# A change to a kernel

A Trainium2 kernel in Tile. Each change is traced through the code before it is run; then its result is given, and at the end why.

## The inputs

From the reference program:

~~~python
D_MODEL = 1024
BATCH = 1
SEQ = 256
DEPTH = 1
GDN_HEADS = 4
GDN_DK = 128
GDN_DV = 128
HG_HEADS = 4
HG_DK = 128
HG_DV = 128
GDN_QK = GDN_HEADS * GDN_DK
GDN_V = GDN_HEADS * GDN_DV
HG_K = HG_HEADS * HG_DK
HG_V = HG_HEADS * HG_DV
D_MIX = GDN_V + HG_V
D_IN = 2 * GDN_QK + 2 * GDN_V + 2 * GDN_HEADS + 2 * HG_K + 2 * HG_V
CONV_K = 4
CHUNK = 64
N_EXPERTS = 64
N_GROUPS = 8
TOPK_GROUPS = 4
TOP_K = 8
D_EXPERT = 256
D_SHARED = 256
ROUTE_SCALE = 2.5
MOE_BLOCK = 128
EPS = 1e-6
kernel_name = "hybrid_gdn_hgrn2_moe_adaln"
_drawn_inputs = setup_inputs
def setup_inputs(seed: int = 0) -> dict:
    key = jax.random.key(seed)
    ks = jax.random.split(key, 24)
    f32 = jnp.float32
    nrm = lambda k, s, sc: jax.random.normal(k, s, f32) * sc
    dt = jnp.exp(jax.random.uniform(ks[8], (DEPTH, GDN_HEADS), f32, np.log(1e-3), np.log(1e-1)))
    return {
        "x": nrm(ks[0], (BATCH, SEQ, D_MODEL), 1.0),
        "c": nrm(ks[1], (BATCH, D_MODEL), 1.0),
        "w_ada": nrm(ks[2], (DEPTH, D_MODEL, 6 * D_MODEL), 0.5 * D_MODEL ** -0.5),
        "b_ada": nrm(ks[3], (DEPTH, 6 * D_MODEL), 0.01),
        "norm1_w": 1.0 + nrm(ks[4], (DEPTH, D_MODEL), 0.02),
        "w_in": nrm(ks[5], (DEPTH, D_MODEL, D_IN), D_MODEL ** -0.5),
        "conv_w": nrm(ks[6], (DEPTH, CONV_K, 2 * GDN_QK + GDN_V), CONV_K ** -0.5),
        "gdn_a_log": jnp.log(jax.random.uniform(ks[7], (DEPTH, GDN_HEADS), f32, 1.0, 16.0)),
        "gdn_dt_bias": dt + jnp.log(-jnp.expm1(-dt)),
        "gdn_norm_w": 1.0 + nrm(ks[9], (DEPTH, GDN_DV), 0.02),
        "hg_lb": nrm(ks[10], (DEPTH + 1, HG_K), 0.1),
        "hg_norm_w": 1.0 + nrm(ks[11], (DEPTH, HG_V), 0.02),
        "w_out": nrm(ks[12], (DEPTH, D_MIX, D_MODEL), D_MIX ** -0.5),
        "norm2_w": 1.0 + nrm(ks[13], (DEPTH, D_MODEL), 0.02),
        "w_router": nrm(ks[14], (DEPTH, D_MODEL, N_EXPERTS), D_MODEL ** -0.5),
        "router_bias": nrm(ks[15], (DEPTH, N_EXPERTS), 0.01),
        "w_gate": nrm(ks[16], (DEPTH, N_EXPERTS, D_MODEL, D_EXPERT), D_MODEL ** -0.5),
        "w_up": nrm(ks[17], (DEPTH, N_EXPERTS, D_MODEL, D_EXPERT), D_MODEL ** -0.5),
        "w_down": nrm(ks[18], (DEPTH, N_EXPERTS, D_EXPERT, D_MODEL), D_EXPERT ** -0.5),
        "ws_gate": nrm(ks[19], (DEPTH, D_MODEL, D_SHARED), D_MODEL ** -0.5),
        "ws_up": nrm(ks[20], (DEPTH, D_MODEL, D_SHARED), D_MODEL ** -0.5),
        "ws_down": nrm(ks[21], (DEPTH, D_SHARED, D_MODEL), D_SHARED ** -0.5),
        "final_norm_w": 1.0 + nrm(ks[22], (D_MODEL,), 0.02),
    }
def setup_inputs(seed=0):
    import zlib
    import numpy as np
    out = dict(_drawn_inputs(seed))
    spreads = {}
    factors = {'norm1_w': 3.298,
     'gdn_norm_w': 17.66,
     'hg_lb': 6.28,
     'hg_norm_w': 19.386,
     'final_norm_w': 7.884,
     'norm2_w': 7.533,
     'router_bias': 4.748}
    for name, (base, spread) in spreads.items():
        noise = np.random.default_rng([zlib.crc32(name.encode()), seed]).standard_normal(out[name].shape)
        drawn = base * np.exp(spread * noise) if base else spread * noise
        out[name] = __import__('jax').numpy.asarray(drawn.astype(out[name].dtype))
    for name, factor in factors.items():
        out[name] = (out[name] * factor).astype(out[name].dtype)
    return out
~~~

## The kernel

This version passes the check below. Parts that the changes do not touch are left out, as marked.

~~~python
from contextlib import ExitStack
import concourse.bass as bass
import concourse.tile as tile
from concourse import mybir
from concourse.bass import ds
from concourse.masks import make_identity
from concourse._compat import with_exitstack
F32 = mybir.dt.float32
F32R = mybir.dt.float32r
I32 = mybir.dt.int32
U32 = mybir.dt.uint32
AF = mybir.ActivationFunctionType
ALU = mybir.AluOpType
AX = mybir.AxisListType
PSUM = bass.MemoryType.PSUM
SP = mybir.EngineType.SP
P = 128
T = 256
D = 1024
NE = 64
FE = 256
EPS = 1e-6
BIG = 1.0e30
AHEAD = [36, 38]
UNITS = [5] * 2 + [4] + [3] * 9 + [2] * 16 + [1] * 21
MAIN = len(UNITS)
SLACK = [
# ... lines 28 to 30 left out
SKIPPABLE = 40
NLD = 6
NPAIR, NDOWN = 6, 5
PIECES = ("v", "gA", "f", "i", "qb", "gB")
COLS = {"v": 1024, "gA": 1536, "f": 2056, "i": 2568, "qb": 3080, "gB": 3592}
SEQ = (
# ... lines 37 to 59 left out
ENG = {
# ... lines 61 to 75 left out
BANKS = {
# ... lines 77 to 89 left out
ORDER = [
# ... lines 91 to 93 left out
def plan_groups():
    units = [(NE + k, 0) for k in range(len(AHEAD))] + [(r, i) for r in ORDER for i in range(UNITS[r])]
    groups = [units[k:k + 4] for k in range(0, len(units), 4)]
    assert sorted(ORDER) == list(range(MAIN)) and len(units) % 4 == 0
    loaded = []
    for g in groups:
        loaded += [r for r in dict.fromkeys(r for r, _ in g) if r not in loaded]
        assert all(r in loaded[-min(NPAIR, NDOWN):] for r, _ in g)
    assert max(ORDER[:max(NPAIR, NDOWN)]) < SKIPPABLE
    return groups
ULIST = [u for g in plan_groups() for u in g]
NMAIN = len(ULIST)
ULIST += SLACK
NU = len(ULIST)
assert NMAIN % 4 == 0 and NU % 4 == 0 and NU <= 128
SLOTS = [32 * (r < MAIN and UNITS[r]) for r in range(NE)]
for r, i in SLACK:
    assert SLOTS[r] == 32 * i
    SLOTS[r] += 32
def column_parts(ranks):
    for n in (4, 2):
        if all(len(set(ranks[i:i + n])) == 1 for i in range(0, 4, n)):
            return [(32 * i, 32 * n, ranks[i]) for i in range(0, 4, n)]
    return [(32 * i, 32, ranks[i]) for i in range(4)]
def shape_constants():
    import numpy as np
    c = np.zeros((3, 128), np.float32)
    c[0, :] = NE
    for u, (r, i) in enumerate(ULIST):
        c[0, u] = r
        c[1, u] = 32 * i if r < NE else -32
    c[2, :NE] = SLOTS
    return c
@with_exitstack
def tile_layer(ctx, tc, x, small, rows, w_ada, w_in, w_out, b_ada, gdn_norm_w, hg_norm_w, norm2_w, w_router, router_bias,
               w_gate, w_up, w_down, ws_gate, ws_up, ws_down, final_norm_w, consts, out, dbg=None):
    nc = tc.nc
    V, S, G, TE = nc.vector, nc.scalar, nc.gpsimd, nc.tensor
    SY = nc.sync
    manual = ExitStack()
    manual.enter_context(tc.manual_schedule())
    def bcast_row(ap1d, n, parts=P):
        return bass.AP(tensor=ap1d.tensor, offset=ap1d.offset, ap=[[0, parts], [1, n]])
    cp = ctx.enter_context(tc.tile_pool(name="const", bufs=1))
    ld = ctx.enter_context(tc.tile_pool(name="load", bufs=3))
    sp_ = ctx.enter_context(tc.tile_pool(name="split", bufs=1))
    keep = ctx.enter_context(tc.tile_pool(name="keep", bufs=1))
    mixer = ExitStack()
    early = ExitStack()
    ep = early.enter_context(tc.tile_pool(name="early", bufs=1, side="right"))
    mp = mixer.enter_context(tc.tile_pool(name="mix", bufs=1))
    tmp = mixer.enter_context(tc.tile_pool(name="tmp", bufs=2))
    ps = mixer.enter_context(tc.tile_pool(name="ps", bufs=2, space=PSUM))
    sps = [sp_.tile([P, 2048], F32R, name=f"wps{k}", tag=f"sp{k}") for k in range(2)]
    quarters = [t[:, 1024 * k:1024 * k + 1024].rearrange("p (a j n) -> p a j n", a=2, j=2) for t in sps for k in range(2)]
    nquarter = [0]
    def psum(name, stream):
        return ps.tile([P, 512], F32, name=name, tag=stream)
    smalls = cp.tile([P, 80], F32, name="smalls")
# ... lines 153 to 156 left out
    x_sb = keep.tile([P, 2, D], F32, name="x_sb")
    loads, tiles, issued = [], {}, [0]
    def queue(key, half, src):
        loads.append((key, half, src))
    def issue(upto):
        while issued[0] < min(upto, len(loads)):
            key, half, src = loads[issued[0]]
            if half is None:
                row_loads(key)
            else:
                if key not in tiles:
                    tiles[key] = ld.tile([P, 2, 8, 256], F32, name=f"ld{key}", tag="ld")
                SY.dma_start(out=tiles[key][:, half, :, :].rearrange("p j n -> p (j n)"), in_=src)
            issued[0] += 1
    def take(key, half, shape=None):
        n = next(n for n, l in enumerate(loads) if l[:2] == (key, half))
        issue(n + NLD)
        return half is not None and tiles[key][:, half, :, :]
    SY.dma_start(out=x_sb, in_=x[0].rearrange("(b p) d -> p b d", p=P))
    NROW = 80
    prow = tmp.tile([NROW, P], F32, name="prow", tag="a0")
    S.dma_start(out=prow, in_=rows)
    cact = cp.tile([P, 8], F32, name="cact")
    S.activation(cact, ctile, AF.Silu)
    gnw = mp.tile([P, P], F32, name="gnw")
    hnw = mp.tile([P, 512], F32, name="hnw")
    g2bc = keep.tile([P, D], F32, name="g2bc")
    g1bc, sh2bc, a2bc = (mp.tile([P, D], F32, name=f"modbc{i}") for i in range(3))
    cst = keep.tile([P, 3, P], F32, name="cst")
    wr = keep.tile([P, 8, NE], F32, name="wr")
    rb = keep.tile([P, NE], F32, name="rb")
    def row_loads(n):
        if n < 4:
            v, t = ((2, g1bc), (4, a2bc), (3, sh2bc), (5, g2bc))[n]
            SY.dma_start(out=t, in_=bcast_row(b_ada[0, 1024 * v:1024 * v + 1024], D))
        elif n == 4:
            SY.dma_start(out=gnw, in_=bcast_row(gdn_norm_w[0], P))
            SY.dma_start(out=hnw, in_=bcast_row(hg_norm_w[0], 512))
            SY.dma_start(out=wr, in_=w_router[0].rearrange("(p j) e -> p j e", j=8))
            SY.dma_start(out=rb, in_=bcast_row(router_bias[0], NE))
            SY.dma_start(out=cst, in_=bass.AP(tensor=consts.tensor, offset=0, ap=[[0, P], [P, 3], [1, P]]))
# ... lines 198 to 217 left out
    ident = cp.tile([P, P], F32, name="ident")
    make_identity(nc, ident)
    ones = cp.tile([P, P], F32, name="ones")
    V.memset(ones, 1.0)
    epsc = cp.tile([P, 2], F32, name="epsc")
    V.memset(epsc, EPS)
    gt = tmp.tile([P, P], F32, name="gt", tag="a0")
    G.affine_select(out=gt, in_=ones, pattern=[[-1, P]], compare_op=ALU.is_gt, fill=0.0, base=0, channel_multiplier=1)
    onesr = mp.tile([P, 2, P], F32R, name="onesr")
    G.tensor_copy(onesr[:, 0, :], ones)
    G.tensor_copy(onesr[:, 1, :], gt)
    lex = cp.tile([P, P], F32, name="lex")
    G.affine_select(out=lex, in_=ones, pattern=[[1, P]], compare_op=ALU.is_ge, fill=0.0, base=0, channel_multiplier=-1)
    ecol = cp.tile([NE, 1], F32, name="ecol")
    G.iota(ecol, pattern=[[0, 1]], base=0, channel_multiplier=1, allow_small_or_imprecise_dtypes=True)
    erow = cp.tile([P, NE], F32, name="erow")
    G.iota(erow, pattern=[[1, NE]], base=0, channel_multiplier=0, allow_small_or_imprecise_dtypes=True)
    places = cp.tile([NE, len(AHEAD)], F32, name="places")
    for k, r in enumerate(AHEAD):
        G.memset(places[:, k:k + 1], r + 1.0)
    levs = mp.tile([P, 5, P], F32, name="levs", tag="w2")
# ... lines 239 to 244 left out
        G.affine_select(out=v, in_=o, pattern=[[-2 * h, nb], [0, h]], compare_op=ALU.is_ge, fill=0.0, base=0, channel_multiplier=1)
        G.affine_select(out=v, in_=v, pattern=[[2 * h, nb], [0, h]], compare_op=ALU.is_gt, fill=0.0, base=h, channel_multiplier=-1)
    lev32 = mp.tile([P, 5, 32], F32, name="lev32")
    ident32 = mp.tile([P, 32], F32, name="ident32")
    bd32 = mp.tile([P, P], F32, name="bd32")
    G.memset(bd32, 0.0)
    for c in range(4):
# ... lines 252 to 254 left out
        G.memset(bd32[ts, ts], 1.0)
    def rstd(t, ss, n):
        root = S.activation(t, ss, AF.Sqrt, bias=epsc[:, 0:1], scale=1.0 / n)
        return root.ins, V.reciprocal(t, t).ins
    def engine(name, default):
        return {"V": V, "G": G, "S": S}[ENG.get(name, default)]
    def bank(name, default):
        return psum(name, BANKS.get(name, default))
    PAIRS = ((0, 0), (0, 1), (1, 0))
    two = lambda t: t.rearrange("p (i n) -> p i n", i=2)
    crep = tmp.tile([P, 8, 32], F32, name="crep", tag="a0")
    rx = cp.tile([P, 2], F32, name="rx")
    xn = mp.tile([P, 2, D], F32, name="xn", tag="kv8")
    xnT = mp.tile([P, 8, T], F32, name="xnT", tag="fk")
    pcol = cp.tile([P, NROW], F32, name="pcol")
    n1col = pcol[:, 0:8]
    convcol = pcol[:, 8:56]
    lbm = cp.tile([P, 4], F32, name="lbm")
    lbe = cp.tile([P, 8], F32, name="lbe")
    lb = cp.tile([P, 4], F32, name="lb")
    omlb = cp.tile([P, 4], F32, name="omlb")
    aexp = cp.tile([P, 4], F32, name="aexp")
    pick = cp.tile([P, 2], F32, name="pick")
# ... lines 278 to 280 left out
    cols = cp.tile([P, 8, 2], F32, name="cols")
    acol = cp.tile([P, 8], F32, name="acol")
    hT = mp.tile([P, 2, 8, T], F32R, name="hT", tag="B16")
    def first_norm():
        V.tensor_copy(crep, cact.unsqueeze(2).to_broadcast([P, 8, 32]))
        junk = [mp.tile([P, D], F32, name=f"junk{b}", tag=("bv", "dec")[b]) for b in range(2)]
        S.activation(junk[0], x_sb[:, 0, :], AF.Square, accum_out=rx[:, 0:1])
        V.scalar_tensor_tensor(junk[1], x_sb[:, 1, :], 1.0, x_sb[:, 1, :], op0=ALU.mult, op1=ALU.mult, accum_out=rx[:, 1:2])
        yield
        S.activation(rx, rx, AF.Sqrt, bias=epsc[:, 0:1], scale=1.0 / D)
        V.reciprocal(rx, rx)
        for b in range(2):
            V.tensor_scalar(xn[:, b, :], x_sb[:, b, :], rx[:, b:b + 1], None, op0=ALU.mult)
    def x_cols(j2):
        pt = bank(f"xT{j2}", "pm")
        for jj in range(2):
            for b in range(2):
                TE.transpose(pt[:, jj * T + b * P:jj * T + b * P + P], xn[:, b, (2 * j2 + jj) * P:(2 * j2 + jj) * P + P], ident)
        yield
        (V.tensor_copy if j2 % 2 else S.copy)(xnT[:, 2 * j2:2 * j2 + 2, :], pt.rearrange("p (j t) -> p j t", t=T))
# ... lines 301 to 316 left out
    def ada(q):
# ... lines 318 to 324 left out
        pmc = tmp.tile([P, 256], F32, name=f"pmc{q}", tag="cacc")
# ... lines 326 to 334 left out
    def h_cols(j):
        S.activation(hT[:, 0, j, :], xnT[:, j, :], AF.Identity, scale=acol[:, j:j + 1], bias=cols[:, j, 0:1])
        hf = tmp.tile([P, T], F32, name=f"hf{j}", tag="xp")
        V.tensor_scalar(hf, xnT[:, j, :], acol[:, j:j + 1], cols[:, j, 0:1], op0=ALU.mult, op1=ALU.add)
        yield
        engine(f"h{j}", "GV"[j % 2]).tensor_tensor(hT[:, 1, j, :], hf, hT[:, 0, j, :].bitcast(F32), op=ALU.subtract)
    ws, pqk = {}, []
    def w_parts(j):
        t = take(f"W{j // 4}", j // 2 % 2).rearrange("p j n -> p (j n)").rearrange("p (j n) -> p j n", j=2)
        if j in (3, 7):
            hi, lo = (ep.tile([P, 1024], F32R, name=f"spw{j}{n}", tag=tag) for n, tag in enumerate(("attT", "LT")))
        else:
            if j == 2:
                w = mp.tile([P, 2, 1024], F32R, name="spw2", tag="kv8")
# ... lines 349 to 355 left out
    def first_columns(j):
        if not pqk:
            pqk.extend(psum(f"pqk{i}", "pj" if i < 2 else "pB") for i in range(4))
        for k in range(3):
            for m in range(8):
                TE.matmul(pqk[m // 2][:, (m % 2) * T:(m % 2) * T + T], lhsT=ws[j][PAIRS[k][0]][:, m * P:m * P + P], rhs=hT[:, PAIRS[k][1], j, :],
                          start=(m % 2 == 0 and j == 0 and k == 0), stop=(m % 2 == 1 and j == 7 and k == 2), skip_group_check=True)
            yield
    parts, pieces = {}, {}
    def into_parts(key, t, q, into=None):
        if into is None:
            into = quarters[nquarter[0] % 4]
            nquarter[0] += 1
        hi, lo = (into[:, a, :, :] for a in range(2))
        S.copy(hi, t[:, 2 * q:2 * q + 2, :])
        engine(f"s_{key}{q}", "GGVG"[q]).tensor_tensor(lo, t[:, 2 * q:2 * q + 2, :], hi.bitcast(F32), op=ALU.subtract)
        parts[key, q] = hi, lo
    def split(name):
        t = take(name[:-1], int(name[-1]))
        for q in range(4):
            into_parts(name, t, q)
            yield
# ... lines 378 to 394 left out
    wbs = ep.tile([P, 2, 8, 8], F32R, name="wbs")
    bla = mp.tile([P, 2, 8], F32, name="bla")
    beta_ = lambda b: bla[:, b, 0:4]
    lahl = mp.tile([P, 2, 2, 4], F32R, name="lahl")
    raw = mp.tile([P, 2, 8], F32, name="raw")
    lns = mp.tile([P, 2, 8], F32, name="lns")
    def raw_decays():
# ... lines 402 to 409 left out
        sums = tmp.tile([8, T], F32, name="sums8", tag="cacc")
# ... lines 411 to 420 left out
        S.activation(lns, lns, AF.Exp, scale=-1.0)
        S.activation(lns, lns, AF.Ln, bias=1.0)
# ... lines 423 to 428 left out
    qT = ep.tile([P, 4, T], F32, name="qT")
    kv = []
    def kv_(i):
        if not kv:
            t = mp.tile([P, 8, T], F32, name="kv_", tag="kv8")
            kv.extend((t[:, 0:4, :], t[:, 4:8, :]))
        return kv[i]
    def conv(nm, m):
# ... lines 437 to 441 left out
        xp = tmp.tile([P, 3 + T], F32, name=f"xp{blk}", tag="xp")
        V.memset(xp[:, 0:3], 0.0)
        S.copy(xp[:, 3:3 + T], pj)
        acc = tmp.tile([P, T], F32, name=f"cacc{blk}", tag="cacc")
        S.activation(acc, pj, AF.Copy, scale=convcol[:, 36 + blk:37 + blk])
# ... lines 447 to 451 left out
    nrm = mp.tile([P, 2, 8], F32, name="nrm")
    irn = mp.tile([P, 2, 8], F32, name="irn")
    cs = mp.tile([P, 2, 4], F32, name="cs")
    ncs = mp.tile([P, 2, 4], F32, name="ncs")
    def norms(nm):
# ... lines 457 to 459 left out
        sq = [tmp.tile([P, 512], F32, name=f"sq{o}{h2}", tag="t2", bufs=4) for h2 in range(2)]
# ... lines 461 to 466 left out
        sums = tmp.tile([P, T], F32, name=f"sums{o}", tag="cacc")
# ... lines 468 to 473 left out
        sl = nrm[:, :, o:o + 4]
# ... lines 475 to 483 left out
    def dec_():
        if "dec" not in gd:
            gd["dec"] = mp.tile([P, 4, 384], F32, name="dec", tag="dec")
        return gd["dec"]
    def decay_parts():
        S.activation(bla[:, :, 0:4], bla[:, :, 0:4], AF.Exp)
        yield
        for b in range(2):
            ml.append([tmp.tile([P, 4, P], F32R, name=f"ml{b}{a}", tag="t2", bufs=4) for a in range(2)])
            for a in range(2):
                engine(f"ml{b}{a}", "GV"[a]).tensor_tensor(ml[b][a], lex.unsqueeze(1).to_broadcast([P, 4, P]),
                                                           lahl[:, a, b, :].bitcast(F32).unsqueeze(2).to_broadcast([P, 4, P]), op=ALU.mult)
            yield
# ... lines 497 to 509 left out
            engine(f"dec{k}", "G").tensor_tensor(dk, dk, lex.unsqueeze(1).to_broadcast([P, 4, P]), op=ALU.mult)
    def mats():
        if "LT" not in gd:
            gd["attT"] = ep.tile([P, 4, 384], F32, name="attT")
            gd["LT"] = ep.tile([P, 4, 384], F32, name="LT")
            for n, (nm, tag) in enumerate((("XT", "w0"), ("LB", "w1"), ("T1", "w2"), ("T5", "w3"))):
                gd[nm] = mp.tile([P, 2, 8, 64] if nm in ("T1", "T5") else [P, 8, P], F32, name=nm, tag=tag)
            gd["L5"] = mp.tile([P, 8, 2, 32], F32, name="L5", tag="bv")
        return gd
    def zeros():
        mats()
        for nm in ("XT", "T1", "T5", "L5"):
            G.memset(gd[nm], 0.0)
            yield
    def kk(h):
        kT = kv_(0)
        LT, LB = mats()["LT"], gd["LB"]
        pk = bank(f"kk{h}", "pA")
        TE.matmul(pk[:, 0:256], lhsT=kT[:, h, 0:P], rhs=kT[:, h, :], start=True, stop=True)
        TE.matmul(pk[:, 256:384], lhsT=kT[:, h, P:T], rhs=kT[:, h, P:T], start=True, stop=True)
        yield
        V.scalar_tensor_tensor(LT[:, h, 0:256], pk[:, 0:256], ncs[:, 0, h:h + 1], dec_()[:, h, 0:256], op0=ALU.mult, op1=ALU.mult)
        V.scalar_tensor_tensor(LT[:, h, 256:384], pk[:, 256:384], ncs[:, 1, h:h + 1], dec_()[:, h, 256:384], op0=ALU.mult, op1=ALU.mult)
        yield
        for b in range(2):
            engine(f"kk{h}", "G").tensor_tensor(LB[:, 2 * h + b, :], LT[:, h, 256 * b:256 * b + P], bd32, op=ALU.mult)
    def qk(h):
        kT = kv_(0)
        pk = bank(f"qk{h}", "pA")
        TE.matmul(pk[:, 0:256], lhsT=kT[:, h, 0:P], rhs=qT[:, h, :], start=True, stop=True)
        TE.matmul(pk[:, 256:384], lhsT=kT[:, h, P:T], rhs=qT[:, h, P:T], start=True, stop=True)
        yield
        V.tensor_tensor(mats()["attT"][:, h, :], pk[:, 0:384], dec_()[:, h, :], op=ALU.mult)
    def inverse():
# ... lines 544 to 547 left out
        X32, XT32 = (tmp.tile([P, 8, 32], F32, name=f"X32{i}", tag="a0") for i in range(2))
# ... lines 549 to 593 left out
        X = mp.tile([P, 8, 64], F32, name="X", tag="w1")
# ... lines 595 to 613 left out
    def blocks5():
        LT, L5 = mats()["LT"], gd["L5"]
        for b in range(2):
            for n in range(2):
                S.copy(L5.rearrange("p (h b) n t -> p h b n t", b=2)[64 * n:64 * n + 32, :, b, n, :], LT[64 * n:64 * n + 32, :, 256 * b + 64 * n + 32:256 * b + 64 * n + 64])
            yield
    def v_rows(b):
        if "v" not in gd:
            gd["v"] = mp.tile([P, 2, 4, P], F32, name="bv", tag="bv")
        pv = bank(f"vr{b}", "pA")
        for h in range(4):
            TE.transpose(pv[:, h * P:h * P + P], kv_(1)[:, h, b * P:b * P + P], ident)
        yield
        V.tensor_tensor(gd["v"][:, b, :, :], pv.rearrange("p (h d) -> p h d", d=P), nrm[:, b, 0:4].unsqueeze(2).to_broadcast([P, 4, P]), op=ALU.mult)
    def solve():
        XT, LT, bv = mats()["XT"], gd["LT"], gd["v"]
        u = gd["u"] = mp.tile([P, 2, 4, P], F32, name="u", tag="w3")
        for b in range(2):
# ... lines 632 to 635 left out
            if b == 0:
                z = mp.tile([P, 4, P], F32, name="z0", tag="w2")
# ... lines 638 to 647 left out
    qBT = ep.tile([P, 4, T], F32, name="qBT")
    hg = {}
    def fk(i):
        if "fk" not in hg:
            hg["fk"] = mp.tile([P, 2, 4, T], F32, name="fk", tag="fk")
        return hg["fk"][:, i, :, :]
    def forget(m):
        pj = pieces[f"f{m // 2}"][m % 2]
        S.activation(fk(0)[:, m, :], pj, AF.Sigmoid)
        S.activation(fk(1)[:, m, :], pj, AF.Sigmoid, scale=-1.0)
        yield
        S.activation(fk(0)[:, m, :], fk(0)[:, m, :], AF.Identity, scale=omlb[:, m:m + 1], bias=lb[:, m:m + 1])
        S.activation(fk(1)[:, m, :], fk(1)[:, m, :], AF.Copy, scale=omlb[:, m:m + 1])
    def qb_silu(m):
        S.activation(qBT[:, m, :], pieces[f"qb{m // 2}"][m % 2], AF.Silu)
        yield
    A32 = ep.tile([P, 2, 4, 32], F32, name="A32", tag="A32")
    def hg_init():
        hg["AT"] = mp.tile([P, 4, 384], F32, name="AT", tag="dec")
        G.memset(hg["AT"], 0.0)
        yield
    def hgrn(b):
# ... lines 670 to 673 left out
        def diag32(nm):
            pa = bank(f"g{nm}{b}", "pB")
            for h in range(4):
                for c in range(4):
                    ts = slice(b * P + 32 * c, b * P + 32 * c + 32)
                    TE.matmul(pa[32 * c:32 * c + 32, 32 * h:32 * h + 32], lhsT=kBT[:, h, ts], rhs=qBT[:, h, ts], start=True, stop=True)
            return pa[:, 0:P].rearrange("p (h t) -> p h t", t=32)
        dg = diag32("d")
        yield
        V.tensor_tensor(blk(qBT), blk(qBT), blk(fT), op=ALU.mult)
        yield
        V.tensor_tensor(A32[:, b, :, :], dg, ident32.unsqueeze(1).to_broadcast([P, 4, 32]), op=ALU.mult)
        for i in range(7):
# ... lines 687 to 707 left out
            if i < 6:
                t2 = mp.tile([P, 4, nb], F32, name=f"tot{i}{b}", tag=f"tot{i % 2}{b}")
                engine(f"tot{i}{b}", "G").tensor_tensor(t2, tl, tr, op=ALU.mult)
# ... lines 711 to 718 left out
    def hg_cross():
        fT, kBT = fk(0), fk(1)
        pa = bank("g7", "pB")
        for hh in range(4):
            TE.matmul(pa[:, hh * P:hh * P + P], lhsT=kBT[:, hh, 0:P], rhs=qBT[:, hh, P:T], start=True, stop=True)
        yield
        S.copy(hg["AT"][:, :, P:2 * P], pa.rearrange("p (h t) -> p h t", t=P))
    def cond(n):
# ... lines 727 to 731 left out
        pa = tmp.tile([P, 2, 256], F32, name=f"pacc{n}", tag="t2", bufs=4)
# ... lines 733 to 735 left out
            engine(f"c{n}", "V").scalar_tensor_tensor(pa, t[:, :, j, :], cact[:, j:j + 1], pa, op0=ALU.mult, op1=ALU.add)
# ... lines 737 to 740 left out
        V.tensor_tensor(dst, dst, two(pc), op=ALU.add)
    sg, po, oT = {}, {}, {}
    st8 = mp.tile([P, 2, 8], F32, name="st8")
    def i_rows(n):
        if "vB" not in hg:
            hg["vB"] = mp.tile([P, 2, 512], F32, name="vB", tag="w1")
        for i in range(2):
            S.copy(hg["vB"][:, n, 256 * i:256 * i + 256], pieces[f"i{i}"][n])
            yield
    def gate(nm, i, b):
        if not sg:
            t = mp.tile([P, 2, 2, 512], F32, name="sgt", tag="kv8")
            sg["A"], sg["B"] = t[:, 0, :, :], t[:, 1, :, :]
        sl = sg[nm][:, b, 256 * i:256 * i + 256]
        S.activation(sl, pieces[f"g{nm}{i}"][b], AF.Silu)
        yield
        take(4, None)
        w = hnw[:, 256 * i:256 * i + 256] if nm == "B" else gnw.unsqueeze(1).to_broadcast([P, 2, P])
        s3 = sl if nm == "B" else sl.rearrange("p (h d) -> p h d", d=P)
        engine(f"t_g{nm}{i}{b}", "V").tensor_tensor(s3, s3, w, op=ALU.mult)
    def o_rows(nm, b):
# ... lines 762 to 771 left out
        sq = tmp.tile([P, 512], F32, name=f"sq{nm}{b}", tag="t2", bufs=4)
# ... lines 773 to 787 left out
    def o_cols(nm, b):
        on = tmp.tile([P, 512], F32, name=f"on{nm}{b}", tag="t2", bufs=4)
# ... lines 790 to 800 left out
        if nm not in oT:
            oT[nm] = mp.tile([P, 2, 4, T], F32R, name=f"oT{nm}", tag={"A": "B16", "B": "fk"}[nm])
# ... lines 803 to 805 left out
        V.tensor_tensor(lo, v, hi.bitcast(F32), op=ALU.subtract)
    fsel = keep.tile([NE, len(AHEAD)], F32, name="fsel")
    taken_ = keep.tile([NE, NE], F32, name="taken_")
    taken32 = keep.tile([NE, 1], F32, name="taken32")
    erow64 = keep.tile([NE, NE], F32, name="erow64")
    ecol64 = keep.tile([NE, 1], F32, name="ecol64")
    which = keep.tile([1, len(AHEAD)], I32, name="which")
    def choose_ahead():
        take(4, None)
        bcol = tmp.tile([NE, 4], F32, name="bcol", tag="bcol")
        jk = tmp.tile([NE, NE], F32, name="jkb", tag="cacc")
# ... lines 817 to 835 left out
    def load_ahead(gu, dn):
        e = nc.values_load(which[0:1, len(ahead):len(ahead) + 1], engines=[SP], min_val=0, max_val=NE - 1)
        for t, src in ((gu[:, 0, :], gsrc), (gu[:, 1, :], usrc), (dn, dsrc)):
            SY.dma_start(out=t, in_=src[ds(e * P, P), :])
        ahead.append((gu, dn))
    def first_ahead():
        issue(len(loads))
        early.close()
        first = ctx.enter_context(tc.tile_pool(name="first", bufs=1, side="right", reuse_waits="tile"))
        load_ahead(first.tile([P, 2, 2048], F32, name="gu0"), first.tile([P, 2048], F32, name="dn0"))
        n2bc = mp.tile([P, D], F32, name="n2bc", tag="bv")
        SY.dma_start(out=n2bc, in_=bcast_row(norm2_w[0], D))
        yield
        V.scalar_tensor_tensor(a2bc, a2bc, 1.0, n2bc, op0=ALU.add, op1=ALU.mult)
    x1 = x_sb
    ss2 = cp.tile([P, 2, 4], F32, name="ss2")
    r2 = cp.tile([P, 2], F32, name="r2")
    py, xa = {}, {}
    def py_(m, b):
        if (m, b) not in py:
            py[m, b] = bank(f"py{m}{b}", ("pj", "pB")[m])
        return py[m, b]
    def out_split(nm, n):
        t = take(f"wo{n // 2}", n % 2)
        for q in range(2):
            into = None
            if nm == "A" and n >= 2:
                into = mp.tile([P, 2, 2, 256], F32R, name=f"spoA{n}{q}", tag=f"w{2 * n - 4 + q}")
            into_parts(f"y{nm}{n}", t, q + 2 * (nm == "B"), into)
            yield
    def out_part(nm, n, b):
        for q in range(2):
            s = parts[f"y{nm}{n}", q + 2 * (nm == "B")]
            for jj in range(2):
                j = 2 * q + jj
                for k, (a, bb) in enumerate(PAIRS):
                    TE.matmul(py_(n // 2, b)[:, 256 * (n % 2):256 * (n % 2) + 256], lhsT=oT[nm][:, bb, j, b * P:b * P + P], rhs=s[a][:, jj, :],
                              start=(nm == "B" and n % 2 == 0 and j == 0 and k == 0), stop=(nm == "A" and n % 2 == 1 and j == 3 and k == 2),
                              skip_group_check=True)
            yield
    hp = []
    def h2p_(b):
        if not hp:
            hpt = ld.tile([P, 2, 2048], F32, name="hpt", tag="ld")
            hp.append(hpt[:, 0, :].rearrange("p (b j q) -> p b j q", b=2, j=8))
            hp.append(hpt[:, 1, :].rearrange("p (j t) -> p j t", j=8))
        return hp[0][:, b, :, :]
    def residual(b, m):
        if b not in xa:
            xa[b] = mp.tile([P, D], F32, name=f"xa{b}", tag=("bv", "dec")[b])
        sl = x1[:, b, m * 512:m * 512 + 512]
        yg = tmp.tile([P, 512], F32, name=f"yg{b}{m}", tag="t2", bufs=4)
        V.tensor_tensor(yg, py_(m, b), g1bc[:, m * 512:m * 512 + 512], op=ALU.mult)
        V.tensor_tensor(sl, sl, yg, op=ALU.add)
        yield
        jk2 = tmp.tile([P, 512], F32, name=f"jk2{b}{m}", tag="t2", bufs=4)
        if ENG.get(f"z{b}{m}", "VS"[not (b and m)]) == "V":
            V.scalar_tensor_tensor(jk2, sl, 1.0, sl, op0=ALU.mult, op1=ALU.mult, accum_out=ss2[:, b, m:m + 1])
        else:
            S.activation(jk2, sl, AF.Square, accum_out=ss2[:, b, m:m + 1])
        yield
        engine(f"xa{b}{m}", "VG"[not (b and m)]).tensor_tensor(xa[b][:, m * 512:m * 512 + 512], sl, a2bc[:, m * 512:m * 512 + 512], op=ALU.mult)
    def second_norm(b):
        V.tensor_tensor(r2[:, b:b + 1], ss2[:, b, 0:1], ss2[:, b, 1:2], op=ALU.add)
        rstd(r2[:, b:b + 1], r2[:, b:b + 1], D)
        yield
        for js in (slice(0, 4), slice(4, 8)):
            V.scalar_tensor_tensor(h2p_(b)[:, js, :].rearrange("p j q -> p q j"), xa[b].rearrange("p (q j) -> p q j", j=8)[:, :, js], r2[:, b:b + 1],
                                   sh2bc.rearrange("p (q j) -> p q j", j=8)[:, :, js], op0=ALU.mult, op1=ALU.add)
            yield
    WORK = {"x": first_norm, "par": params, "ba": raw_decays, "ml": decay_parts, "z0": zeros, "inv": inverse, "l5": blocks5, "u": solve,
# ... lines 907 to 938 left out
    for op in SEQ.split():
        if op not in started:
            started[op] = WORK[op]()
        next(started[op], None)
# ... lines 943 to 947 left out
    mo = ctx.enter_context(tc.tile_pool(name="moe", bufs=2, reuse_waits="tile"))
    wp2 = ctx.enter_context(tc.tile_pool(name="wmore", bufs=1, reuse_waits="tile"))
    pgu = ctx.enter_context(tc.tile_pool(name="psgu", bufs=1, space=PSUM, reuse_waits="tile"))
    pg_ = ctx.enter_context(tc.tile_pool(name="psg", bufs=2, space=PSUM, reuse_waits="tile"))
    pht = ctx.enter_context(tc.tile_pool(name="psht", bufs=1, space=PSUM, reuse_waits="tile"))
    pac = ctx.enter_context(tc.tile_pool(name="psacc", bufs=1, space=PSUM, reuse_waits="tile"))
    acc = {(b, n): pac.tile([P, 512], F32, name=f"acc{b}{n}") for b in range(2) for n in range(2)}
    tmp = mp = mo
    def psum2(name):
        return pg_.tile([P, 512], F32, name=name, tag="psg")
    psum = psum2
    lds = [ld.tile([P, 2, 2048], F32, name=f"wbl{k}", tag="ld") for k in range(3)]
    wps2 = [wp2.tile([P, 2, 2048], F32, name=f"wbp{k}", tag="wp", bufs=2) for k in range(2)]
    pairs = [lds[0], ahead[0][0], lds[1], wps2[0], wps2[1], lds[2]]
    sps = [sp_.tile([P, 2048], F32, name=f"wbs{k}", tag=f"sp{k}") for k in range(2)]
    downs = [sps[0], ahead[0][1], sps[1]] + [wp2.tile([P, 2048], F32, name=f"wbd{k}", tag="wd", bufs=2) for k in range(2)]
# ... lines 964 to 967 left out
    fbc = mo.tile([P, D], F32, name="fbc", bufs=1)
    nc.sync.dma_start(out=fbc, in_=bcast_row(final_norm_w, D))
    load_ahead(pairs[2], downs[2])
    h2hi = mo.tile([P, 2, D], F32R, name="h2hi", bufs=1)
    h2lo = mo.tile([P, 2, D], F32R, name="h2lo", bufs=1)
    h2pf = h2p.rearrange("p b j q -> p b (j q)")
    ev = [None]
    def h2_cols(b):
        for j4 in range(2):
            pt = psum(f"ph{b}{j4}")
            for j in range(4):
                TE.transpose(pt[:, j * P:j * P + P], h2p[:, b, 4 * j4 + j, :], ident)
            ev[0] = S.copy(h2T[:, 4 * j4:4 * j4 + 4, b * P:b * P + P], pt.rearrange("p (j t) -> p j t", t=P)).ins
    def glu(pgate, name):
        sg = mo.tile([P, FE], F32, name=f"sg{name}", tag="sg", bufs=1)
        S.activation(sg, pgate[:, 0:FE], AF.Silu)
        hh = mo.tile([P, 2, P], F32, name=f"hh{name}", tag="hh")
        V.tensor_tensor(hh.rearrange("p j q -> p q j"), sg.rearrange("p (q j) -> p q j", j=2),
                        pgate[:, FE:2 * FE].rearrange("p (q j) -> p q j", j=2), op=ALU.mult)
        return hh
    moved = [None]
    def trans_h(hh, name):
        ph = pht.tile([P, 512], F32, name=f"pht{name}", tag="pht")
        for j in range(2):
            TE.transpose(ph[:, j * P:j * P + P], hh[:, j, :], ident)
        hT_ = mo.tile([P, 2, P], F32, name=f"hTt{name}", tag="hTt")
        moved[0] = S.copy(hT_.rearrange("p j t -> p (j t)"), ph[:, 0:2 * P]).ins
        return hT_
    def dense_gate(pg2, gu, hT_all, b, js):
        for j in js:
            for i in range(2):
                TE.matmul(pg2[:, i * FE:i * FE + FE], lhsT=hT_all[j // 4][:, j % 4, b * P:b * P + P], rhs=gu[:, i, j * FE:j * FE + FE],
                          start=(j == 0 and i == 0), stop=(j == 7 and i == 1), skip_group_check=True)
    def dense_down(hh, dn, b, name, stop):
        hT_ = trans_h(hh, f"{name}{b}")
        for n in range(2):
            for j in range(2):
                TE.matmul(acc[b, n], lhsT=hT_[:, j, :], rhs=dn[:, j * D + n * 512:j * D + n * 512 + 512], start=(j == 0), stop=(stop and j == 1),
                          skip_group_check=True)
    def add_sums(b, n, name):
        sl = slice(n * 512, n * 512 + 512)
        y = mo.tile([P, 512], F32, name=f"y{name}{b}{n}", tag="yd")
        V.tensor_tensor(y, acc[b, n], g2bc[:, sl], op=ALU.mult)
        V.tensor_tensor(x1[:, b, sl], x1[:, b, sl], y, op=ALU.add)
    ring = [1 + len(AHEAD)]
    def wtiles():
        k = ring[0]
        ring[0] += 1
        return pairs[k % len(pairs)], downs[k % len(downs)]
    ident2 = keep.tile([P, NE], F32, name="ident2")
    for i in range(2):
# ... lines 1019 to 1021 left out
    pgs = [pool.tile([P, 512], F32, name=f"pgs{b}", tag=tag) for b, (pool, tag) in enumerate(((pgu, "pgu"), (pht, "pht")))]
    mask = keep.tile([P, 2, NE], F32, name="mask")
    gates = keep.tile([P, 2, NE], F32, name="gates")
    for b in range(2):
        h2_cols(b)
    dense_gate(pgs[0], sgu, h2Th, 0, range(2))
    plT = psum("plT")
    for j in range(8):
        TE.matmul(plT[64 * (j % 2):64 * (j % 2) + 64, 0:T], lhsT=wr[:, j, :], rhs=h2T[:, j, :], start=(j < 2), stop=(j >= 6))
    lgt = tmp.tile([P, T], F32, name="lgt", tag="yd")
    V.tensor_copy(lgt, plT[:, 0:T])
    pl = psum("pl")
    for b in range(2):
        TE.matmul(pl[:, b * NE:b * NE + NE], lhsT=lgt[:, b * P:b * P + P], rhs=ident2, start=True, stop=True)
    sc = tmp.tile([P, 2, NE], F32, name="sc", tag="sc", bufs=1)
    S.activation(sc.rearrange("p b e -> p (b e)"), pl[:, 0:2 * NE], AF.Sigmoid)
    sel = tmp.tile([P, 2, NE], F32, name="sel", tag="sel", bufs=1)
    V.tensor_tensor(sel, sc, rb.unsqueeze(1).to_broadcast([P, 2, NE]), op=ALU.add)
    m8 = tmp.tile([P, 2, 8, 8], F32, name="m8", tag="m8", bufs=1)
# ... lines 1041 to 1043 left out
    small_ = lambda name, n=8: tmp.tile([P, 2, n], F32, name=name, tag=name, bufs=1)
# ... lines 1045 to 1047 left out
        V.max(out=g8[:, b, :], in_=gs[:, b, :])
    V.memset(g8[:, :, 4:8], 3.0 * BIG)
    for b in range(2):
        V.match_replace(out=gr[:, b, :], in_to_replace=g8[:, b, :], in_values=gs[:, b, :], imm_value=-BIG)
    V.tensor_scalar(gm, gr, -BIG, None, op0=ALU.is_equal)
    V.tensor_scalar(go, gm, 1.0, BIG, op0=ALU.subtract, op1=ALU.mult)
    groups = lambda t: t.rearrange("p b (g e) -> p (b g) e", e=8)
    each = lambda t: t.rearrange("p b g -> p (b g)").unsqueeze(2).to_broadcast([P, 16, 8])
    V.tensor_tensor(groups(sel), groups(sel), each(gm), op=ALU.mult)
    V.tensor_tensor(groups(sel), groups(sel), each(go), op=ALU.add)
    sr = tmp.tile([P, 2, NE], F32, name="sr", tag="sr", bufs=1)
    for b in range(2):
        V.max(out=t8[:, b, :], in_=sel[:, b, :])
    for b in range(2):
        V.match_replace(out=sr[:, b, :], in_to_replace=t8[:, b, :], in_values=sel[:, b, :], imm_value=-3.0 * BIG)
    V.tensor_scalar(mask, sr, -3.0 * BIG, None, op0=ALU.is_equal)
    def scaled_gates():
        for b in range(2):
            V.scalar_tensor_tensor(gates[:, b, :], sc[:, b, :], 1.0, mask[:, b, :], op0=ALU.mult, op1=ALU.mult, accum_out=gsum[:, b, :])
        V.reciprocal(gsum, gsum)
        for b in range(2):
            V.tensor_scalar(gates[:, b, :], gates[:, b, :], gsum[:, b, :], 2.5, op0=ALU.mult, op1=ALU.mult)
# ... lines 1070 to 1077 left out
    krow = tmp.tile([NE, NE], F32, name="krow", tag="krow", bufs=1)
    V.scalar_tensor_tensor(krow, pcn[0:NE, 0:NE], 0.0, erow64, op0=ALU.max, op1=ALU.subtract)
    kcol = cp.tile([NE, 1], F32, name="kcol")
    V.scalar_tensor_tensor(kcol, pcc[0:NE, 0:1], 0.0, ecol64, op0=ALU.max, op1=ALU.subtract)
    ccol = cp.tile([NE, 1], F32, name="ccol")
    G.tensor_tensor(ccol, kcol, ecol64, op=ALU.add)
    cmp = tmp.tile([NE, NE], F32, name="cmp", tag="cmp", bufs=1)
    rank = keep.tile([NE, 1], F32, name="rank")
    V.tensor_scalar(cmp, krow, kcol, 0.0, op0=ALU.is_gt, op1=ALU.add, accum_out=rank)
    perm = keep.tile([NE, NE], F32, name="perm")
    V.tensor_scalar(perm, erow[0:NE, :], rank, None, op0=ALU.is_equal)
    permu = keep.tile([NE, P], F32, name="permu")
# ... lines 1090 to 1096 left out
    order = keep.tile([1, 2 * NE], I32, name="order")
    V.tensor_copy(order, por[0:1, 0:2 * NE])
    over = keep.tile([1, NE + 1], I32, name="over")
    ov = tmp.tile([1, NE + 1], F32, name="ov", tag="over")
# ... lines 1101 to 1103 left out
    posm = keep.tile([P, 2, NE], F32, name="posm")
# ... lines 1105 to 1110 left out
    posu = keep.tile([P, 2, P], F32, name="posu")
    pTt = keep.tile([NE, 2, 2, P], F32, name="pTt")
    ptt = psum("ptt")
    for b in range(2):
        TE.transpose(ptt[0:NE, b * P:b * P + P], posm[:, b, :], ident)
        TE.transpose(ptt[0:NE, 256 + b * P:256 + b * P + P], gates[:, b, :], ident)
    V.tensor_scalar(pTt[:, 0, :, :].rearrange("p b t -> p (b t)"), ptt[0:NE, 0:256], taken32, None, op0=ALU.subtract)
    S.copy(pTt[:, 1, :, :].rearrange("p b t -> p (b t)"), ptt[0:NE, 256:512])
    ptu = psum("ptu")
    for b in range(2):
        TE.matmul(ptu[:, b * P:b * P + P], lhsT=pTt[:, 0, b, :], rhs=permu, start=True, stop=True)
        TE.matmul(ptu[:, 256 + b * P:256 + b * P + P], lhsT=pTt[:, 1, b, :], rhs=permu, start=True, stop=True)
    V.tensor_tensor(posu, ptu[:, 0:256].rearrange("p (b u) -> p b u", u=P), cst[:, 1, :].unsqueeze(1).to_broadcast([P, 2, P]), op=ALU.subtract)
    ghl = keep.tile([P, 2, P // 4, 8], F32R, name="ghl", tag="wr")
    pgt = ptu[:, 256:512].rearrange("p (b g i) -> p b g i", b=2, i=4)
    S.copy(ghl[:, :, :, 0:4], pgt)
    V.tensor_tensor(ghl[:, :, :, 4:8], pgt, ghl[:, :, :, 0:4].bitcast(F32), op=ALU.subtract)
    iota1 = keep.tile([P, 32], F32, name="iota1")
    G.iota(iota1, pattern=[[1, 32]], base=1, channel_multiplier=0, allow_small_or_imprecise_dtypes=True)
# ... lines 1130 to 1132 left out
    sl_ = tmp.tile([1, NU - NMAIN + ng + 1], F32, name="sl", tag="over")
    further = keep.tile([1, ng + 1], I32, name="further")
    V.tensor_tensor(sl_[:, 0:4 * ng], psl[0:1, 0:4 * ng], cst[0:1, 1, NMAIN:NU], op=ALU.subtract)
    V.tensor_reduce(sl_[:, 4 * ng:5 * ng], sl_[:, 0:4 * ng].rearrange("p (g i) -> p g i", i=4), axis=AX.X, op=ALU.max)
    V.tensor_reduce(sl_[:, 5 * ng:5 * ng + 1], sl_[:, 4 * ng:5 * ng], axis=AX.X, op=ALU.max)
    V.tensor_tensor(sl_[:, 5 * ng:5 * ng + 1], sl_[:, 5 * ng:5 * ng + 1], ov[:, NE:NE + 1], op=ALU.max)
    V.tensor_copy(further, sl_[:, 4 * ng:5 * ng + 1])
    for b in range(2):
        with tc.issue_after(ev[0]):
            S.copy(h2hi[:, b, :], h2pf[:, b, :])
        G.tensor_tensor(h2lo[:, b, :], h2pf[:, b, :], h2hi[:, b, :].bitcast(F32), op=ALU.subtract)
    blk4 = keep.tile([P, 2, 4], F32, name="blk4")
# ... lines 1145 to 1153 left out
    late = []
    def load_gate(r, skippable):
        gu, dn = wtiles()
        e = nc.values_load(order[0:1, r:r + 1], engines=[SP], min_val=0, max_val=NE - 1)
        kw = {}
        if skippable and r >= SKIPPABLE:
            n = nc.values_load(order[0:1, NE + r:NE + r + 1], engines=[SP], min_val=0, max_val=T)
            kw["cond"] = n > 0
        nc.sync.dma_start(out=gu[:, 0, :], in_=gsrc[ds(e * P, P), :], **kw)
        nc.sync.dma_start(out=gu[:, 1, :], in_=usrc[ds(e * P, P), :], **kw)
        late.append((dn, dsrc[ds(e * P, P), :], kw))
        return gu, dn
    def load_downs(left, halves=False):
        todo = [late.pop(0) for _ in range(max(len(late) - left, 0))]
        if not halves:
            for t, src, kw in todo:
                nc.sync.dma_start(out=t, in_=src, **kw)
            return
        for n in range(2):
            for t, src, kw in todo:
                t, src = (a.rearrange("p (j f) -> p j f", j=2)[:, :, n * 512:n * 512 + 512] for a in (t, src))
                nc.sync.dma_start(out=t, in_=src, **kw)
    last_pe = [None]
    def te(fn, *args, **kw):
        with ExitStack() as st:
            if last_pe[0] is not None:
                st.enter_context(tc.issue_after(last_pe[0]))
            last_pe[0] = fn(*args, **kw).ins
    class Batch:
        def __init__(self, u0, n, name):
            self.n, self.name = n, name
            self.sm = mo.tile([P, 2, 256], F32R, name=f"sm{name}", tag="sm")
            for b in range(2):
                V.tensor_tensor(self.sm[:, b, 0:32 * n].rearrange("p (u w) -> p u w", w=32),
                                iota1.unsqueeze(1).to_broadcast([P, n, 32]),
                                posu[:, b, u0:u0 + n].unsqueeze(2).to_broadcast([P, n, 32]), op=ALU.is_equal)
            self.xg = [mo.tile([P, 4, 256], F32, name=f"xg{name}{i}", tag=f"xg{i}", bufs=2 - i) for i in range(2)]
            self.st = mo.tile([P, 2, 2, P], F32R, name=f"st{name}", tag="st")
        def rows(self):
            k = self.n // 4
            pst = pg_.tile([P, 512], F32, name=f"pst{self.name}", tag="psg")
            for g in range(k):
                for b in range(2):
                    te(TE.transpose, pst[:, (2 * g + b) * P:(2 * g + b + 1) * P], self.sm[:, b, g * P:g * P + P].bitcast(F32), ident)
            S.copy(self.st[:, 0:k], pst[:, 0:256 * k].rearrange("p (g b t) -> p g b t", b=2, t=P))
        def gather(self, j2):
            w = 32 * self.n
            pg = pg_.tile([P, 512], F32, name=f"pg{self.name}{j2}", tag="psg")
            for jj in range(2):
                j = 2 * j2 + jj
                for i, (b, src) in enumerate(((0, h2hi), (1, h2hi), (0, h2lo), (1, h2lo))):
                    te(TE.matmul, pg[:, jj * 256:jj * 256 + w], lhsT=src[:, b, j * P:j * P + P], rhs=self.sm[:, b, 0:w],
                       start=(i == 0), stop=(i == 3))
            (V.tensor_copy if j2 % 2 else S.copy)(self.xg[j2 // 2][:, 2 * (j2 % 2):2 * (j2 % 2) + 2, 0:w],
                                                  pg.rearrange("p (j s) -> p j s", s=256)[:, :, 0:w])
    def run_groups(u0, u1, prefix, skippable):
# ... lines 1210 to 1213 left out
        def batch(k):
            return Batch(starts[k], min(8, u1 - starts[k]), f"{prefix}{starts[k]}")
        def scatter(n, st, yhl, name, first, stop):
            for k in range(2):
                for b in range(2):
                    te(TE.matmul, acc[b, n], lhsT=st[:, b, :], rhs=yhl[n][k], start=(first and k == 0), stop=(stop and k == 1), skip_group_check=True)
        before = None
        for k, u in enumerate(groups):
# ... lines 1222 to 1225 left out
            for r in dict.fromkeys(r for r, _ in units):
                if r not in w:
                    w[r] = load_gate(r, skippable)
                    if not last:
                        load_downs(1)
            if last:
                load_downs(0, True)
            if k == 0:
                nxt = batch(0)
                nxt.rows()
                for j2 in range(4):
# ... lines 1237 to 1248 left out
            pgu_ = pgu.tile([P, 512], F32, name=f"pgu{name}", tag="pgu")
# ... lines 1250 to 1255 left out
            for r, _ in ULIST[u + 4:min(u + 8, u1)]:
                if r not in w and not ahead_:
                    w[r] = load_gate(r, skippable)
                    ahead_ = 1
            load_downs(ahead_)
            if before and not last:
                for n in range(2):
                    scatter(n, *before, not skippable and k == 1, False)
            ph = pht.tile([P, 512], F32, name=f"pht{name}", tag="pht")
            for b in range(2):
# ... lines 1266 to 1272 left out
            hT_ = mo.tile([P, 2, P], F32, name=f"hTt{name}", tag="hTt")
            moved[0] = S.copy(hT_.rearrange("p j t -> p (j t)"), ph[:, 0:2 * P]).ins
            gc = mo.tile([P, 1], F32, name=f"gc{name}", tag="gc")
            g4 = mo.tile([P, 8], F32, name=f"g4{name}", tag="g4")
# ... lines 1277 to 1280 left out
            for n in range(2):
                pyd = pg_.tile([P, 512], F32, name=f"py{name}{n}", tag="psg")
# ... lines 1283 to 1286 left out
                if last and n:
                    yh = mo.tile([P, 512], F32, name=f"yh{name}{n}", tag="yh")
# ... lines 1289 to 1291 left out
                yh, yl = (mo.tile([P, 512], F32R, name=f"y{c}{name}{n}", tag=f"y{c}") for c in "hl")
                if last:
                    y = mo.tile([P, 512], F32, name=f"y{name}{n}", tag="yd")
# ... lines 1295 to 1317 left out
    def last_norm(name):
        ss3 = mo.tile([P, 2, 2], F32, name=f"ss3{name}", tag="ss3")
        r3 = mo.tile([P, 2], F32, name=f"r3{name}", tag="r3")
        o = {}
        def square(b, n):
            sl = slice(n * 512, n * 512 + 512)
            jk = mo.tile([P, 512], F32, name=f"jk{name}{b}{n}", tag="yd")
            o[b, n] = mo.tile([P, 512], F32, name=f"o{name}{b}{n}", tag=f"y{'hl'[n]}")
            if b and n:
                V.scalar_tensor_tensor(jk, x1[:, b, sl], 1.0, x1[:, b, sl], op0=ALU.mult, op1=ALU.mult, accum_out=ss3[:, b, n:n + 1])
            else:
                S.activation(jk, x1[:, b, sl], AF.Square, accum_out=ss3[:, b, n:n + 1])
            if b == 0:
                G.tensor_tensor(o[b, n], x1[:, b, sl], fbc[:, sl], op=ALU.mult)
        def factor(b):
            V.tensor_tensor(r3[:, b:b + 1], ss3[:, b, 0:1], ss3[:, b, 1:2], op=ALU.add)
            return rstd(r3[:, b:b + 1], r3[:, b:b + 1], D)
        def scale(b, n):
            sl = slice(n * 512, n * 512 + 512)
            if b:
                i = V.scalar_tensor_tensor(o[b, n], x1[:, b, sl], r3[:, b:b + 1], fbc[:, sl], op0=ALU.mult, op1=ALU.mult)
            else:
                i = S.activation(o[b, n], o[b, n], AF.Copy, scale=r3[:, b:b + 1])
            nc.sync.dma_start(out=out[0, b * P:b * P + P, sl], in_=o[b, n])
            return i.ins
# ... lines 1343 to 1356 left out
    with tc.If(more > 0):
# ... lines 1358 to 1362 left out
        with tc.If(nover > 0):
            left = mo.tile([P, 2, NE], F32, name="left", bufs=1)
            pls = pg_.tile([P, 512], F32, name="pls", tag="psg")
# ... lines 1366 to 1371 left out
            hsT = [mo.tile([P, 4, T], F32, name=f"hsT{i}", tag=f"xg{i}", bufs=2 - i) for i in range(2)]
            for j in range(8):
                hs = mo.tile([P, 2, P], F32, name=f"hs{j}", tag="hh")
                V.tensor_tensor(hs, h2hi[:, :, j * P:j * P + P].bitcast(F32), h2lo[:, :, j * P:j * P + P].bitcast(F32), op=ALU.add)
                pt = pg_.tile([P, 512], F32, name=f"plt{j}", tag="psg")
# ... lines 1377 to 1379 left out
            with tc.For_i(0, NE, 1) as iv:
                nov = nc.values_load(over[0:1, ds(iv, 1)], min_val=-T, max_val=T)
                with tc.If(nov > 0):
# ... lines 1383 to 1386 left out
                    gl = mo.tile([P, 2], F32, name="gl")
                    for b in range(2):
                        V.tensor_copy(gl[:, b:b + 1], left[:, b, ds(iv, 1)])
                    for b in range(2):
                        pgo = pgu.tile([P, 512], F32, name=f"pgo{b}", tag="pgu")
# ... lines 1392 to 1398 left out
_OUTS = [((1, T, D), "float32")]
# ... lines 1400 to 1402 left out
    def blocks(w, n, order):
        k = w.shape[0] // P
        if order == "jp":
            w = w.reshape(k, P, -1, n).transpose(2, 1, 0, 3)
        else:
            w = w.reshape(P, k, -1, n).transpose(2, 0, 1, 3)
        return w.reshape(-1, P, k * n)
# ... lines 1410 to 1425 left out
def kernel(**inputs):
# ... lines 1427 to 1433 left out
    for name, a in laid_out(inputs).items():
        a = _np.ascontiguousarray(a)
        arrays[f"in_{name}_dram"] = a
        args.append(nc.dram_tensor(f"in_{name}_dram", a.shape, _mybir.dt.from_np(a.dtype), kind="ExternalInput").ap())
    for i, (shape, dtype) in enumerate(_OUTS):
        dt = _mybir.dt.from_np(_np.dtype(dtype))
        args.append(nc.dram_tensor(f"out_{i}_dram", shape, dt, kind="ExternalOutput").ap())
# ... lines 1441 to 1445 left out
~~~

## The check

Each version is built for the chip and then run in the instruction-level simulator with its race detector on. The run must end, and the outputs must be finite and agree with the reference within bounds. A version can fail by a data race, a semaphore race, a deadlock, NaN or inf, wrong values, a read of memory that it has not written, or a refusal by the build. The simulator fills memory that was never written with NaN and refuses most reads of bytes that still belong to an earlier tile. Tile gives a tile its slot at its first write; tiles of one tag take their slots in the order in which the code first writes them, while other ready work may be reordered; a deadlock over slots is found when the kernel is built. The race detector takes semaphore waits and drains, with what follows from them, as order. Queue order serves between TensorE's matmuls and transposes, except in the row-tile case below; on another engine it does not order a compute instruction's write after an earlier compute instruction's read, whatever the distance. It also counts as data races, when nothing orders them, two engines on one PSUM bank and 32-partition quadrant, reads included; two matmuls from different row tiles of one tiling mode into one bank and quadrant; and two Pool instructions in which different Q7 cores both read or both write the same 16 partitions, the cores being counted from each operand's start partition. A wait on an engine's compute instruction covers its earlier compute instructions. Most reads of SBUF or PSUM bytes last written under another tensor's name are refused, padding included.

## Change 1, to the kernel above

~~~diff
--- before.py
+++ after.py
@@ -87,6 +87,7 @@
     "pA", "gA0": "pB", "c5": "pm", "otB1": "pA", "c7": "pB", "u1": "pB", "otB0": "pj", "oA0": "pB", "oA1": "pj",
     "py00": "pm", "py01": "pA", "otA0": "pA", "py11": "pm", "py10": "pj", "otA1": "pj",
 }
+BETWEEN = (0, 1)
 ORDER = [
     14, 12, 22, 19, 24, 15, 37, 11, 43, 13, 35, 18, 16, 6, 46, 8, 39, 4, 31, 10, 47, 1, 29, 23, 36, 38, 45, 0, 40, 32, 42, 7, 27,
     26, 20, 5, 17, 3, 28, 25, 34, 2, 44, 30, 9, 41, 21, 33, 48,
@@ -894,10 +895,17 @@
         else:
             S.activation(jk2, sl, AF.Square, accum_out=ss2[:, b, m:m + 1])
         yield
-        engine(f"xa{b}{m}", "VG"[not (b and m)]).tensor_tensor(xa[b][:, m * 512:m * 512 + 512], sl, a2bc[:, m * 512:m * 512 + 512], op=ALU.mult)
+        if (b, m) != BETWEEN:
+            scaled_rows(b, m, engine(f"xa{b}{m}", "VG"[not (b and m)]))
+    def scaled_rows(b, m, e):
+        sl = slice(m * 512, m * 512 + 512)
+        e.tensor_tensor(xa[b][:, sl], x1[:, b, sl], a2bc[:, sl], op=ALU.mult)
     def second_norm(b):
         V.tensor_tensor(r2[:, b:b + 1], ss2[:, b, 0:1], ss2[:, b, 1:2], op=ALU.add)
-        rstd(r2[:, b:b + 1], r2[:, b:b + 1], D)
+        S.activation(r2[:, b:b + 1], r2[:, b:b + 1], AF.Sqrt, bias=epsc[:, 0:1], scale=1.0 / D)
+        if b == BETWEEN[0]:
+            scaled_rows(*BETWEEN, V)
+        V.reciprocal(r2[:, b:b + 1], r2[:, b:b + 1])
         yield
         for js in (slice(0, 4), slice(4, 8)):
             V.scalar_tensor_tensor(h2p_(b)[:, js, :].rearrange("p j q -> p q j"), xa[b].rearrange("p (q j) -> p q j", j=8)[:, :, js], r2[:, b:b + 1],
@@ -1029,7 +1037,7 @@
     for j in range(8):
         TE.matmul(plT[64 * (j % 2):64 * (j % 2) + 64, 0:T], lhsT=wr[:, j, :], rhs=h2T[:, j, :], start=(j < 2), stop=(j >= 6))
     lgt = tmp.tile([P, T], F32, name="lgt", tag="yd")
-    V.tensor_copy(lgt, plT[:, 0:T])
+    lgt_copy = V.tensor_copy(lgt, plT[:, 0:T]).ins
     pl = psum("pl")
     for b in range(2):
         TE.matmul(pl[:, b * NE:b * NE + NE], lhsT=lgt[:, b * P:b * P + P], rhs=ident2, start=True, stop=True)
@@ -1140,7 +1148,10 @@
     for b in range(2):
         with tc.issue_after(ev[0]):
             S.copy(h2hi[:, b, :], h2pf[:, b, :])
-        G.tensor_tensor(h2lo[:, b, :], h2pf[:, b, :], h2hi[:, b, :].bitcast(F32), op=ALU.subtract)
+    def h2_low(b):
+        return V.tensor_tensor(h2lo[:, b, :], h2pf[:, b, :], h2hi[:, b, :].bitcast(F32), op=ALU.subtract).ins
+    with tc.issue_after(lgt_copy):
+        h2_low(0)
     blk4 = keep.tile([P, 2, 4], F32, name="blk4")
     for i in range(4):
         G.memset(blk4[32 * i:32 * i + 32, :, :], 0.0)
@@ -1233,6 +1244,8 @@
             if k == 0:
                 nxt = batch(0)
                 nxt.rows()
+                if skippable:
+                    h2_low(1)
                 for j2 in range(4):
                     nxt.gather(j2)
             if k % 2 == 0:
~~~

### Trace

1. The hunks, in order.
 - `BETWEEN = (0, 1)`: a new module constant, no memory.
 - `residual`: the multiply into `xa[b]` moves into `scaled_rows` and is skipped for (0, 1).
 - `second_norm`: `rstd` is opened up. For b = 0, `scaled_rows(0, 1, V)` goes between the Sqrt on ScalarE and the reciprocal on VectorE. It touches `xa[0]` (tag "bv"), `x1`, `a2bc` and `r2`.
 - `lgt_copy` keeps the instruction of an existing copy.
 - `h2lo` is now written by VectorE instead of GpSimd. Half 0 follows `lgt_copy`.
 - `run_groups`: half 1 of `h2lo` is written at k == 0 when `skippable`, between `nxt.rows()` and the gathers.

2. Values in `scaled_rows(0, 1, V)`. The slice is `slice(512, 1024)`, so the output is `xa[0][:, 512:1024]` and the inputs are `x1[:, 0, 512:1024]` and `a2bc[:, 512:1024]`. These are the same bytes as the removed expression with b = 0, m = 1. The pairs (0,0), (1,0) and (1,1) still go through `residual` with their former engines. `second_norm(1)` has `b == BETWEEN[0]` false, so no pair is computed twice and none is dropped.

3. Is `xa[0]` present when `second_norm(0)` starts? It is created in the first step of `residual(0, ·)`. `second_norm(0)` begins by reading `ss2[:, 0, 1:2]`, which `residual(0,1)` writes in its second step, after `tensor_tensor(sl, sl, yg, op=ALU.add)`. The final `x1` rows therefore also exist by then. The generator of (0,1) now simply ends after its second yield, and `next(started[op], None)` accepts that.

4. Could `a2bc` be unfinished at the new place? Its last write is the second step of `first_ahead`. The old reader could, in principle, have stood between the first two steps of `second_norm(0)`, so the new reader may be a little earlier in code order. `SEQ` is left out, so its exact order is not available. No printed line puts the `a2bc` write after the new read. The other half, `xa00`, needs the same finished `a2bc`. This leaves a small remainder, not a fault.

5. Ordering around `xa[0]`. VectorE writes columns 512 to 1023, the engine chosen for `xa00` writes 0 to 511, and VectorE reads both in the `scalar_tensor_tensor` with `js`. The Trainium skill's VectorE page warns that a read after a write on that engine is not safe through the drain alone. Here the tile is tracked, so the dependency to the later read is derived, and the reciprocal also lies between. The reciprocal still depends on the Sqrt through `r2[:, b:b+1]`. The Sqrt does not need `xa`, and the multiply does not need the Sqrt, so there is no cycle. The tag "bv" has one slot, and `n2bc`, an earlier holder, is last read by the `a2bc` write that the new multiply itself requires.

6. Is the lost return of `rstd` used? `second_norm` discarded it before. `last_norm` still calls `rstd`, which remains defined.

7. Operand rules for `h2_low`. Both inputs are `[P, D]` in SBUF starting at partition 0, as does the output, so the different-quadrant hang does not apply. The output is F32R, as in `V.tensor_tensor(lo, v, hi.bitcast(F32), op=ALU.subtract)`. The arithmetic is unchanged.

8. Does `tc.issue_after(lgt_copy)` make a cycle? `h2_low(0)` needs `h2pf` and `h2hi[:, 0]`. The latter is an `S.copy` after `ev[0]`. `lgt_copy` needs `plT`, which needs `h2T` and `wr`. Neither needs `h2lo`. The edge joins two VectorE instructions, with the target earlier in code, so it points backward only.

9. Is half 1 of `h2lo` written before its first read? For k = 0 the order is `nxt = batch(0)`, `nxt.rows()`, `h2_low(1)`, then `gather(0)` to `gather(3)`. `rows` reads `self.sm`, not `h2lo`. `gather` reads `(1, h2lo)` in its i = 3 matmul, so PE waits for the VectorE write. Later batches come after. The call inside `with tc.If(more > 0)` is partly left out; with `skippable` false it finds `h2lo` already filled, and the `hs` loop in the overflow path reads the same filled tile. A second write by another skippable call would give the same values.

10. Lifetime of `h2pf`, now read later. If it is the `hpt` view, it sits in pool `ld`, tag "ld", 3 slots, and `wbl0` to `wbl2` follow under that tag. `wbl0` and `wbl1` are `pairs[0]` and `pairs[2]`; the latter is loaded by `load_ahead(pairs[2], downs[2])` well before the old `h2lo` writes too. `wbl2` is `pairs[5]`. `ring` starts at 3, so the first three `load_gate` calls take `pairs[3]`, `pairs[4]`, `pairs[5]`.

11. When is that third call? UNITS sums to 10 + 4 + 27 + 32 + 21 = 94, plus 2 ahead = 96 units. Group 0 is the two ahead units and rank 14 twice; group 1 is 12, 12, 22, 22. With the ahead ranks already in `w` (the seeding line is left out), rank 14 takes `pairs[3]` before the k = 0 block, rank 12 takes `pairs[4]` after it by the one-ahead loop, and rank 22 takes `pairs[5]` at k = 1. So `wbl2` is first written after `h2_low(1)` in code, and its DMA waits for that read to release the slot.

12. Can that wait close a loop? `h2_low(1)` needs `h2hi[:, 1]` and `h2pf`. None of these needs the weights of rank 22. Rank 14's loads use `wps2[0]`, which is not in tag "ld". In the middle groups and the last one, k is nonzero and the hunk does nothing. The psg ring (2 slots) holds `pst`, then `pg`; `pst` is emptied by ScalarE, and the odd gathers by VectorE copies that come after `h2_low(1)`. No loop forms.

13. Removed GpSimd work. The two subtracts carried waits on the `h2hi` copies. The `blk4` memsets that follow use none of that data and depend on their own tile. PE's waits on `h2lo` move to VectorE through the tile's dependencies. No PSUM operand is added, so no bank pair is new.

14. Forecast. No fault follows from the printed lines. The riskiest access is the delayed read of `h2pf` in `h2_low(1)`; it closes because `ring = [1 + len(AHEAD)]` puts `lds[2]` at the third load, after it. The remainder is the unseen `SEQ` position of `a2bc` and the left-out lines of `run_groups`. A pass is expected.

Verdict before the run: it passes the check (chance of passing: 88 in 100).

### Result

The version passed the check. It also gave the right result on a Trainium2 chip.

## Why change 1 passed

A near version deadlocked:

~~~text
DeadlockException: Deadlock detected!
Tile smm16_3467 (needed by I-3468, InstTensorTensor from kernel.py::1198) is waiting for a slot of tag 'sm' of pool 'moe' (bufs=2); all of that tag's slots are held by smm0_3181, smm8_3233.
Tile wbl2_2911 (needed by I-3361, InstDMACopy from kernel.py::1173) is waiting for a slot of tag 'ld' of pool 'load' (bufs=3); all of that tag's slots are held by hpt_2873, wbl0_2909, wbl1_2910.
If the tiles on a line above must be live at the same time, raise bufs= for their tag or give some of them another tag.
  line 1454, in kernel: with _tile.TileContext(nc) as tc:
~~~

From that version to this one:

~~~diff
--- before.py
+++ after.py
@@ -1245,5 +1245,5 @@
                 nxt = batch(0)
                 nxt.rows()
-                if not skippable:
+                if skippable:
                     h2_low(1)
                 for j2 in range(4):
~~~

The danger is the slot of `hpt`, the tile behind `h2p_`. It shares tag "ld" (three slots) with `wbl0`, `wbl1` and `wbl2`, so `wbl2`, which is `pairs[5]`, can be loaded only after the last read of `h2pf`. The second half's read is now `h2_low(1)`. Under `if skippable:` it is written at k == 0 of the main groups, before the load that first takes `pairs[5]`, and it needs only `h2hi`, `h2pf` and VectorE.

The near version had `if not skippable:`, which leaves the main groups without that call; the read of half 1 then falls to a non-skippable call of `run_groups`, later in code. Its message fits: `wbl2_2911`, needed by an `InstDMACopy`, waits while `hpt_2873`, `wbl0_2909` and `wbl1_2910` hold all three "ld" slots. The second line shows `smm16_3467` waiting on `smm0_3181` and `smm8_3233`; likely the main batches cannot retire because their groups need weights behind the blocked load. The message prints both waits, not the path between them. The deciding rule comes from the code and the message: a slot is freed only after its holder's last read. No chip run of the near version exists, since the build stopped.

The trace in hindsight. The forecast was right. Steps 9 to 12 decided it: step 9 places the write of `h2lo` half 1 before `gather(0)`, and steps 10 and 11 put `wbl2` at the third load, after `h2_low(1)`. Recounted: `ring` starts at 3, so the loads take `pairs[3]`, `pairs[4]`, `pairs[5]`; UNITS sums to 94, plus 2 is 96. One side remark is false, without weight for the verdict: step 9 says that a second write of half 1 by another skippable call would give the same values, but such a call would read `h2pf` after the first write of `wbl2`, so `hpt` would keep its slot and the build would deadlock as in the near version. Step 11 rests on the left-out seeding of `w` and the left-out lines of `run_groups`; step 10 on `h2p` being the `hpt` view, which the near message supports by naming `hpt_2873` as a holder. The result settles the doubt of step 4 about `a2bc` and `SEQ` as far as the check goes.

To carry over. When a read of an old tile is moved later, check that it is still written before the first write of the tile that takes over its slot, and that a condition on the moved read selects the call that runs first.
